# A change to a kernel

A Trainium2 kernel in Tile. Each change is traced through the code before it is run; then its result is given, and at the end why.

## The inputs

From the reference program:

~~~python
D_MODEL = 1024
BATCH = 1
SEQ = 128
DEPTH = 2
DEC_BATCH = 1
DEC_SEQ = 512
PAST_LEN = 128
GRID_W = 64
N_HEADS = 8
KV_HEADS = 2
HEAD_DIM = 64
Q_GROUP = N_HEADS // KV_HEADS
ATTN_WIDTH = N_HEADS * HEAD_DIM
KV_WIDTH = KV_HEADS * HEAD_DIM
WINDOW = 128
BLOCK = 128
AXIS_ROT = HEAD_DIM // 2
ROPE_BASE = 10000.0
LRU_WIDTH = 512
LRU_BLOCKS = 8
LRU_BW = LRU_WIDTH // LRU_BLOCKS
LRU_C = 8.0
CONV_W = 4
CONV_LEFT = 2
FOURIER_WIDTH = 512
FOURIER_GROUPS = 4
FOURIER_GW = FOURIER_WIDTH // FOURIER_GROUPS
D_FF = 2816
N_BRANCH = 3
N_SUB = 3
EPS = 1e-6
NEG = -1e30
IN_WIDTH = ATTN_WIDTH + 2 * KV_WIDTH + 2 * LRU_WIDTH + FOURIER_WIDTH
SPLITS = [ATTN_WIDTH,
          ATTN_WIDTH + KV_WIDTH,
          ATTN_WIDTH + 2 * KV_WIDTH,
          ATTN_WIDTH + 2 * KV_WIDTH + LRU_WIDTH,
          ATTN_WIDTH + 2 * KV_WIDTH + 2 * LRU_WIDTH]
kernel_name = "hybrid_diffusion_prefix_step"
f32 = jnp.float32
~~~

The reference program's inputs, by name, type and shape:

~~~text
x_prompt: float32 [1, 128, 1024]
x_sample: float32 [1, 512, 1024]
c: float32 [1, 1024]
cache_k: float32 [1, 2, 128, 2, 64]
cache_v: float32 [1, 2, 128, 2, 64]
state_lru: float32 [1, 2, 2, 512]
c_ctx: float32 [1024]
w_ada: float32 [2, 1024, 9216]
b_ada: float32 [2, 9216]
norm_w: float32 [2, 3, 1024]
final_norm_w: float32 [1024]
ffn1_wg: float32 [2, 1024, 2816]
ffn1_wu: float32 [2, 1024, 2816]
ffn1_wd: float32 [2, 2816, 1024]
ffn2_wg: float32 [2, 1024, 2816]
ffn2_wu: float32 [2, 1024, 2816]
ffn2_wd: float32 [2, 2816, 1024]
w_in: float32 [2, 1024, 2304]
w_branch_gate: float32 [2, 1024, 3072]
b_branch_gate: float32 [2, 3072]
attn_sink: float32 [2, 8]
w_attn_out: float32 [2, 512, 1024]
conv_w: float32 [2, 4, 512]
conv_b: float32 [2, 512]
lru_wa: float32 [2, 2, 8, 64, 64]
lru_ba: float32 [2, 2, 512]
lru_wi: float32 [2, 2, 8, 64, 64]
lru_bi: float32 [2, 2, 512]
lru_lambda: float32 [2, 2, 512]
w_lru_out: float32 [2, 512, 1024]
w_fourier_out: float32 [2, 512, 1024]
w_o: float32 [2, 1024, 1024]
~~~

## The kernel

This version passes the check below. Parts that the changes do not touch are left out, as marked.

~~~python
from collections import deque
from itertools import chain
import numpy as np
import concourse.bacc as bacc
import concourse.bass as bass
import concourse.tile as tile
from concourse import mybir
from concourse.bass_utils import run_bass_kernel_spmd
F32 = mybir.dt.float32
F32R = mybir.dt.float32r
BF = mybir.dt.bfloat16
AF = mybir.ActivationFunctionType
OP = mybir.AluOpType
AX = mybir.AxisListType
D, DEPTH, SEQ, LS, T, HT = 1024, 2, 128, 512, 640, 320
NK = 8
THIRDS = [(0, 6), (6, 8), (14, 8)]
EPS = 1e-6
XW, CW = 648, 644
PIECES = {0: [(0, 128, 0), (128, 320, 1)], 1: [(320, 640, 1)]}
SEGS = ((0, 0, 128), (131, 128, 512))
_SM = {}
def _sm_layout():
    n = 0
    for name, w in (("bada", DEPTH * 72), ("nw", DEPTH * 24), ("fnw", 8), ("gb", DEPTH * 24), ("cw", DEPTH * 16),
                    ("cb", DEPTH * 4), ("ba", DEPTH * 8), ("bi", DEPTH * 8), ("lam", DEPTH * 8), ("st", DEPTH * 8),
                    ("cT", 16), ("sink", DEPTH * 8)):
        _SM[name] = n
        n += w
    return n
NSM = _sm_layout()
ON_PE = ("PP", "PP", "PV", "PV", "PV", "PV", "PV", "PV")
CVD = 2
WARM = (20, 13, 1, 1, 8)
ON_POOL = (0, 4)
PUMPS = (2, 5)
AHEAD = 4
FILL = 32
NGATE = 2
NTMP = 4
LRU_AT = {"a": {0: 0, 4: 1}, "f": {2: 2, 5: 3}, "r": {}}
WA = [f"WA{i}" for i in range(8)]
MM = 0.147
PROD = 12 * MM
COST = {512: 0.65, 640: 0.78, 1024: 1.22, "sums": 1.3}
def classical(l, s):
    return 6 if (l, s) == (0, 0) else 4
def _plan():
    out = []
    c = lambda *key, w=1024: out.append(("c", key, w))
    for l in range(DEPTH):
        for s in (0, 2):
            if s == 2:
# ... lines 54 to 74 left out
                for d in range(8):
                    c(l, "wo", d)
            for f0, nf in THIRDS:
                n = classical(l, s) if f0 == 0 else 0
                for f in range(f0, f0 + n):
                    c(l, s, "g", f)
                    c(l, s, "u", f)
                for f in range(f0 + n, f0 + nf, 2):
                    out.append(("s", (l, s, "g", f), 1024))
                    out.append(("s", (l, s, "u", f), 1024))
                for d in range(8):
                    c(l, s, "d", f0, d, w=nf * 128)
    return out
PLAN = _plan()
second = lambda key: key[:3] + (key[3] + 1,)
LOADS = [x for kind, key, w in PLAN for x in ([(key, w)] if kind == "c" else [(key, w), (second(key), w)])]
STORED = [k for k, _ in LOADS if k[1] != "ft"]
WROW = {k: i for i, k in enumerate(STORED)}
NPE_ADA = 16
class Core:
    def __init__(self, tc, pools, io):
        self.tc, self.nc, self.io = tc, tc.nc, io
        self.sb, self.ps, self.dr = pools
# ... lines 98 to 108 left out
        self.paced, self.gen, self.t4, self.bg2 = False, None, None, deque()
        self.bg, self.credit = deque(), 0.0
    def t(self, tag, shape, dt=F32, name="t"):
        self.uid += 1
        return self.sb.tile(shape, dt, name=f"{name}_{self.uid}", tag=tag)
    def tmp2(self, dt=F32):
        self.ntmp += 1
        self.odd = None
        return self.t(f"tmp{self.ntmp % NTMP}", [128, 2 * HT], dt, "tmp")
    def tmp(self, w=HT):
        if self.odd is not None:
            t, self.odd = self.odd, None
            return t[:, HT:HT + w]
        t = self.tmp2()
        self.odd = t
        return t[:, :w]
    def pair(self, d):
        t = self.t(f"X{d // 2}", [128, 2, T], F32, "x")
        return [t[:, 0, :], t[:, 1, :]]
    def pump(self, n=99, loads=99):
        nc = self.nc
        while self.n_dma < len(LOADS) and loads:
            if len(self.raw_free) <= (max(0, self.ada_max - len(self.ada_ready)) if self.ada else 0):
                break
            loads -= 1
            key, w = LOADS[self.n_dma]
            tag = self.raw_free.pop(0)
            r = self.t(tag, [128, 1032], F32, "raw")
            self.raw[key] = (r, tag)
            src = self.io["ft"] if key[1] == "ft" else self.io["w"][WROW[key], :, :w]
            nc.sync.dma_start(r[:, :w], src)
            self.n_dma += 1
        self.steps(n)
    def steps(self, n):
        while n > 0 and self.n_split < len(PLAN):
            kind, key, w = PLAN[self.n_split]
            if not (self.one(key, w) if kind == "c" else self.operand(key)):
                return
            self.n_done += 1
            n -= 1
    def arena_for(self, key, name):
        a = self.place(key)
        if a is None:
            return None
        self.free_arenas.remove(a)
        self.arena[name] = a
        return self.t(a, [128, 2, 1032], F32R, "w")
    def one(self, key, w):
        nc = self.nc
        if key not in self.raw:
# ... lines 159 to 165 left out
        def low():
            nc.vector.tensor_tensor(t[:, 1, :w], r[:, :w], t[:, 0, :w].bitcast(F32), op=OP.subtract)
            self.w[key] = t
            self.raw_free.append(tag)
            self.pump(0)
# ... lines 171 to 177 left out
    def operand(self, key):
        nc = self.nc
        k2 = second(key)
        if self.later is not None or key not in self.raw or self.step and k2 not in self.raw:
# ... lines 182 to 184 left out
        L, R = slice(0, 512), slice(512, 1024)
        tt = nc.vector.tensor_tensor
        def split(name, src, w=1024, tag=None):
            if name == "e":
                a = next((a for a in ("WE0", "WE1") if a not in self.arena.values()), None)
                if a is None:
                    return False
                self.arena[key, name] = a
                t = self.t(a, [128, 2, 512], F32R, "w")
            else:
                t = self.arena_for(key, (key, name))
                if t is None:
                    return False
            nc.scalar.activation(t[:, 0, :w], src, AF.Copy)
            def low():
                tt(t[:, 1, :w], src, t[:, 0, :w].bitcast(F32), op=OP.subtract)
                self.w[key, name] = t
                if tag:
                    self.raw_free.append(tag)
            self.bg.append((COST[w], low))
            return True
# ... lines 206 to 224 left out
        else:
            if not split("c", r1[:, :1024], tag=tag1):
                return False
            del self.raw[key], self.raw[k2]
            self.n_split += 1
            self.step = -1
        self.step += 1
        self.pump(0)
        return True
    def place(self, key):
        l, s = key[0], key[1]
# ... lines 236 to 244 left out
        if s == "q":
            free.sort(key=lambda a: a not in WA[4:7])
        elif s == 2:
            free.sort(key=lambda a: a in WA[:4])
        return free[0] if free else None
    def get(self, key):
        while key not in self.w:
            if self.bg and (key in self.arena or self.operand_blocked()):
                self.work()
                continue
            if self.later and key in self.arena:
                self.later.popleft()()
                continue
            n = self.n_done
            self.pump(1)
            assert self.n_done > n, (key, self.free_arenas, self.arena)
        return self.w[key]
    def work(self):
        c, f = self.bg.popleft()
        self.credit -= c
        f()
    def slot(self, cost, time=PROD, ada=0, early=0):
        self.paced = True
        self.credit = min(self.credit + time - cost, time)
        for _ in range(len(self.bg)):
            if self.credit < self.bg[0][0] / 2:
                break
            self.work()
        def mod(n):
            while n > 0 and self.credit > 0 and self.ada_ready:
                self.ada_step(1)
                self.credit -= 2 * COST[1024]
                n -= 1
        mod(early)
        while self.gen and self.credit > 0:
            if not next(self.gen):
                self.gen = None
            self.credit -= 1.35
        while len(self.bg) < 3:
            n = self.n_done
            s = self.n_split < len(PLAN) and PLAN[self.n_split][0] == "s" and self.step in (2, 3)
            if s and self.credit < COST["sums"] / 2:
                break
            self.pump(1)
            if self.n_done == n:
                break
            if s:
                self.credit -= COST["sums"]
        while self.t4 and self.credit > 0.4:
            if next(self.t4, None) is None:
                self.t4 = None
            self.credit -= 0.9
        while self.bg2 and self.credit > self.bg2[0][0] / 2:
            self.work2()
        mod(ada)
        self.paced = False
    def work2(self):
        c, f = self.bg2.popleft()
        self.credit -= c
        f()
    def flush(self):
        while self.gen and next(self.gen):
            pass
        self.gen = None
    def operand_blocked(self):
        if self.n_split == len(PLAN) or PLAN[self.n_split][0] == "c":
            return False
        key = PLAN[self.n_split][1]
        return self.step in (2, 3) and (key, "  ea"[self.step]) not in self.w
    def clear(self):
        while self.bg:
            self.work()
        while self.bg2:
            self.work2()
    def done(self, key):
        del self.w[key]
        a = self.arena.pop(key)
        if not a.startswith("WE"):
            self.free_arenas.append(a)
    def mm3(self, out, wt, c0, x, first, last):
        mm = self.nc.tensor.matmul
        wh, wl = wt[:, 0, c0:c0 + 128], wt[:, 1, c0:c0 + 128]
        mm(out, wh, x[0], start=first, stop=False)
        mm(out, wh, x[1], start=False, stop=False)
        mm(out, wl, x[0], start=False, stop=last)
    def banks(self, n):
        out = [self.ring[(self.nring + i) % len(self.ring)] for i in range(n)]
        self.nring = (self.nring + n) % len(self.ring)
        return out
    def use_banks(self, ring):
        if sorted(ring) != sorted(self.ring):
            self.ring, self.nring = list(ring), 0
    def gemm(self, key, n, rhs, half, c0=0, bank=None):
        wt = self.get(key)
        o = self.bank[self.banks(1)[0] if bank is None else bank][:, :HT]
        for k in range(n):
            hi, lo = rhs(k)
            s = slice(half * HT, half * HT + HT)
            self.mm3(o, wt, c0 + k * 128, (hi[:, s], lo[:, s]), k == 0, k == n - 1)
        return o
    def strassen(self, key, base, post):
        o = [self.bank[base + n][:, :HT] for n in range(4)]
        h0, h1 = slice(0, HT), slice(HT, 2 * HT)
        hs = lambda k, s: (self.hh[k][:, s], self.hl[k][:, s])
        b11, b21 = lambda j: hs(j, h0), lambda j: hs(j + 4, h0)
        b22, t4 = lambda j: hs(j + 4, h1), lambda j: hs(j, h1)
        t = lambda n: lambda j: self.T[n, j]
        prods = (("a", 0, b11, 0), ("b", 0, t(2), 1), ("c", 0, t(3), 2), ("c", 1, t(1), 3),
                 ("a", 1, b21, 0), ("e", 0, t4, 2), ("b", 1, b22, 3))
        for n, (part, c, x, b) in enumerate(prods):
            wt = self.get((key, part))
            if part == "e" and self.t4:
                for _ in self.t4:
                    pass
                self.t4 = None
            for j in range(4):
                c0 = c * 512 + j * 128
                wh, wl = wt[:, 0, c0:c0 + 128], wt[:, 1, c0:c0 + 128]
                xh, xl = x(j)
                for i, (w, v) in enumerate(((wh, xh), (wh, xl), (wl, xh))):
                    self.nc.tensor.matmul(o[b], w, v, start=n < 4 and j + i == 0, stop=j == 3 and i == 2,
                                          skip_group_check=True)
            if n in (3, 4, 5, 6):
                self.done((key, part))
            post[n](o)
    def hr(self, k):
        return self.hh[k], self.hl[k]
    def gemm_h(self, key, half, bank=None):
        return self.gemm(key, NK, self.hr, half, bank=bank)
    def mod(self, l, i, ty, cond, d):
        return self.mods[:, l, ty, cond, i * 8 + d:i * 8 + d + 1]
    def small(self, name, c, n=1):
        b = _SM[name] + c
        return self.sm[:, b:b + n]
    def queue_ada(self, l, i, types):
        for ty in types:
            for d in range(8):
                self.ada.append((l, i, ty, d))
    def ada_load(self):
        while self.ada and self.raw_free and len(self.ada_ready) < self.ada_max:
            l, i, ty, d = self.ada.pop(0)
            tag = self.raw_free.pop(0)
            r = self.t(tag, [128, 1032], F32, "ra")[:, :D]
            self.nc.sync.dma_start(r, self.io["ada"][l * 72 + (i * 3 + ty) * 8 + d])
            self.ada_ready.append((l, i, ty, d, r, tag))
    def ada_step(self, n):
        for _ in range(n):
            self.ada_load()
            if not self.ada_ready:
                return
            l, i, ty, d, r, tag = self.ada_ready.pop(0)
            for c in range(2):
                self.nc.vector.scalar_tensor_tensor(
# ... lines 398 to 403 left out
    def ada_until(self, l, i, ty):
        while any(a[:3] == (l, i, ty) for a in self.ada) or any(a[:3] == (l, i, ty) for a in self.ada_ready):
            self.ada_step(1)
    def fin_ada(self, l, i, ty, d0, n):
        nc = self.nc
        j = (i * 3 + ty) * 8 + d0
        for c in range(2):
            m = self.mods[:, l, ty, c, i * 8 + d0:i * 8 + d0 + n]
            b = self.small("bada", l * 72 + j, n)
            nc.vector.tensor_tensor(m, m, b, op=OP.add)
            if ty == 1:
                nc.vector.scalar_tensor_tensor(m, m, 1.0, self.small("nw", l * 24 + i * 8 + d0, n),
                                               op0=OP.add, op1=OP.mult)
            elif ty == 2:
                nc.vector.tensor_scalar(m, m, 0.5, None, op0=OP.mult)
    def stats(self, d, half):
        nc = self.nc
        s = slice(half * HT, half * HT + HT)
        if d == 0:
            nc.scalar.activation(self.acc[half], self.x[d][:, s], AF.Square)
        else:
            q = self.tmp()
            nc.scalar.activation(q, self.x[d][:, s], AF.Square)
            nc.vector.tensor_tensor(self.acc[half], self.acc[half], q, op=OP.add)
    def accsplit(self, half):
        nc = self.nc
        t = self.tmp2(F32R)
        self.ahi, self.alo = t[:, :HT], t[:, HT:]
        nc.scalar.activation(self.ahi, self.acc[half], AF.Copy)
        nc.vector.tensor_tensor(self.alo, self.acc[half], self.ahi.bitcast(F32), op=OP.subtract)
    def ones_mm(self):
        mm = self.nc.tensor.matmul
        o = self.bank[self.banks(1)[0]][:, :HT]
        mm(o, self.ones, self.ahi, start=True, stop=False)
        mm(o, self.ones, self.alo, start=False, stop=True)
        return o
    def post(self, *sums):
        nc = self.nc
        ms, r0, r1, r2 = ([self.tmp() for _ in sums] for _ in range(4))
        each = [(j, half, o) for j, (half, o) in enumerate(sums)]
        for j, half, o in each:
            nc.vector.tensor_scalar(ms[j], o, 1.0 / D, EPS, op0=OP.mult, op1=OP.add)
        for j, half, o in each:
            nc.scalar.activation(r0[j], o, AF.Abs_reciprocal_sqrt, scale=1.0 / D, bias=self.eps)
        for j, half, o in each:
            nc.vector.tensor_tensor(r1[j], r0[j], r0[j], op=OP.mult)
        for j, half, o in each:
            nc.vector.scalar_tensor_tensor(r2[j], r1[j], -0.5, ms[j], op0=OP.mult, op1=OP.mult)
        for j, half, o in each:
            nc.vector.scalar_tensor_tensor(self.rstd[half], r2[j], 1.5, r0[j], op0=OP.add, op1=OP.mult)
    def hmake(self, l, i, half, ks, pumps=(), low1=None):
        nc = self.nc
        for ty in (0, 1):
            self.ada_until(l, i, ty)
        todo = [(k, h) for k in ks for h in ((half,) if half in (0, 1) else half)]
        hx = {}
        sl = lambda h: slice(h * HT, h * HT + HT)
        def pre(j):
            k, half = todo[j]
            hx[j] = self.tmp()
            nc.gpsimd.tensor_tensor(hx[j], self.x[k][:, sl(half)], self.rstd[half], op=OP.mult)
        def high(j):
            k, half = todo[j]
            h = hx[j]
            for a, b, c in PIECES[half]:
                p = h[:, a - half * HT:b - half * HT]
                if c == 0:
                    nc.scalar.activation(p, p, AF.Identity, bias=self.mod(l, i, 0, c, k), scale=self.mod(l, i, 1, c, k))
                else:
                    nc.vector.tensor_scalar(p, p, self.mod(l, i, 1, c, k), self.mod(l, i, 0, c, k),
                                            op0=OP.mult, op1=OP.add)
            nc.scalar.activation(self.hh[k][:, sl(half)], h, AF.Copy)
        def low(j):
            k, half = todo[j]
            e = low1 if low1 and half else nc.vector
            e.tensor_tensor(self.hl[k][:, sl(half)], hx[j], self.hh[k][:, sl(half)].bitcast(F32), op=OP.subtract)
        n = len(todo)
        for j in range(min(n, 3)):
            pre(j)
        for j in range(n + 1):
            if j < n:
                high(j)
                if j + 3 < n:
                    pre(j + 3)
            if j:
                low(j - 1)
                while self.later:
                    self.later.popleft()()
                if j - 1 in pumps:
                    self.later = deque()
                    self.pump(1)
        self.later = None
    def yout(self, half, ks):
        nc = self.nc
        for k in ks:
            y = self.tmp()
            s = slice(half * HT, half * HT + HT)
            nc.vector.scalar_tensor_tensor(y, self.x[k][:, s], self.small("fnw", k), self.rstd[half],
                                           op0=OP.mult, op1=OP.mult)
            nc.sync.dma_start(self.io["y"][k, :, s], y)
    def xadd(self, l, i, d, half, o):
        nc = self.nc
        for a, b, c in PIECES[half]:
            nc.vector.scalar_tensor_tensor(self.x[d][:, a:b], o[:, a - half * HT:b - half * HT],
                                           self.mod(l, i, 2, c, d), self.x[d][:, a:b], op0=OP.mult, op1=OP.add)
    def tail(self, l, i, key, n, rhs, ahead):
        nc = self.nc
        self.ada_until(l, i, 2)
        nxt = (l, i + 1) if i < 2 else (l + 1, 0)
        fin = nxt[0] == DEPTH
        if not fin:
            for ty in (0, 1):
                self.ada_until(*nxt, ty)
        def prod(d, half):
            o = self.gemm(key(d), n, rhs, half)
            if half == 1:
                self.done(key(d))
            return o
        def evac(d, half, o):
            self.xadd(l, i, d, half, o)
            self.stats(d, half)
        def unit(d, half):
            evac(d, half, prod(d, half))
        def h(half, ks):
            if fin:
                self.yout(half, ks)
            else:
                self.hmake(nxt[0], nxt[1], half, ks, PUMPS)
        nc.scalar.activation(self.warm, self.one1, AF.Abs_reciprocal_sqrt)
        for d in range(ahead):
            unit(d, 0)
            self.pump(1)
        for d in range(8 - ahead):
            unit(d, 1)
            self.pump(1)
            unit(d + ahead, 0)
        self.accsplit(0)
        last = [(8 - ahead, prod(8 - ahead, 1))]
        self.post((0, self.ones_mm()))
        for d in range(9 - ahead, 8):
            last.append((d, prod(d, 1)))
        h(0, range(8))
        if fin:
            self.finish(l, i, last)
            return
        for d, o in last:
            evac(d, 1, o)
        self.accsplit(1)
        self.pump(2)
    def finish(self, l, i, last):
        nc = self.nc
        mm = nc.tensor.matmul
        s = slice(HT, 2 * HT)
        x = [t[:, s] for t in self.x]
        qs = []
        def square(d):
            qs.append(self.tmp())
            nc.scalar.activation(qs[-1], x[d], AF.Square)
        def scale(d):
            nc.scalar.activation(x[d], x[d], AF.Copy, scale=self.small("fnw", d))
        add = lambda: nc.vector.tensor_tensor(self.acc[1], self.acc[1], qs.pop(0), op=OP.add)
        for d in range(8 - len(last)):
            scale(d)
        for n, (d, o) in enumerate(last):
            if d == 7:
                add()
            self.xadd(l, i, d, 1, o)
            if d == 7:
                self.accsplit(1)
            square(d)
            if 0 < n and d < 7:
                add()
        o = self.bank[self.banks(1)[0]][:, :HT]
        mm(o, self.ones, self.ahi, start=True, stop=False)
        mm(o, self.ones, self.alo, start=False, stop=False)
        mm(o, self.ones.bitcast(F32), qs[0], start=False, stop=True)
        self.post((1, o))
        for d in range(8 - len(last), 8):
            scale(d)
        for d in range(8):
            y = self.tmp()
            e = nc.gpsimd if d in ON_POOL else nc.vector
            e.tensor_tensor(y, x[d], self.rstd[1], op=OP.mult)
            (nc.scalar if d in ON_POOL else nc.sync).dma_start(self.io["y"][d, :, s], y)
    def group(self, keys, half):
        wts = [self.get(k) for k in keys]
        os = [self.bank[b][:, :HT] for b in self.banks(len(keys))]
        s = slice(half * HT, half * HT + HT)
        for k in range(NK):
            for wt, o in zip(wts, os):
                self.mm3(o, wt, k * 128, (self.hh[k][:, s], self.hl[k][:, s]), k == 0, k == NK - 1)
        if half == 1:
            for k in keys:
                self.done(k)
        return os
    def norm1(self, l, i):
        self.post((1, self.ones_mm()))
        self.hmake(l, i, 1, range(8))
    def second_half(self, l, i):
        nc = self.nc
# ... lines 604 to 609 left out
        def mul(k):
            nc.vector.tensor_tensor(self.xf[k], self.x[k][:, s], self.rstd[1], op=OP.mult)
            nc.scalar.activation(self.xf[k], self.xf[k], AF.Identity, bias=self.mod(l, i, 0, 1, k),
                                 scale=self.mod(l, i, 1, 1, k))
            nc.scalar.activation(self.hh[k][:, s], self.xf[k], AF.Copy)
        def low(k):
            nc.vector.tensor_tensor(self.hl[k][:, s], self.xf[k], self.hh[k][:, s].bitcast(F32), op=OP.subtract)
# ... lines 617 to 621 left out
    def whole(self):
        t = [self.t(f"RA{6 + n}", [128, 2 * XW], F32, "xf") for n in range(2)]
        self.xf = [t[k // 4][:, k % 4 * HT:k % 4 * HT + HT] for k in range(8)]
    def sums(self, again):
# ... lines 626 to 629 left out
        if again:
            self.whole()
            for k in (0, 4, 1, 5, 2, 6, 3, 7):
                tt(self.xf[k], f(self.hh[k][:, h1]), f(self.hl[k][:, h1]), op=OP.add)
                if k >= 4:
                    yield True
        assert all(a in self.free_arenas for a in WA[4:])
        tiles = []
# ... lines 638 to 640 left out
        self.T = {}
        for n, (t, j) in enumerate((t, j) for t in (2, 3, 1) for j in range(4)):
            x = tiles[n // 3][:, n % 3]
            self.T[t, j] = x[:, 0, :], x[:, 1, :]
        def split(dst, src):
            nc.scalar.activation(dst[0], src, AF.Copy)
            return lambda: tt(dst[1], src, f(dst[0]), op=OP.subtract)
        lows = []
        for j in range(4):
            x12, x22 = self.xf[j], self.xf[j + 4]
# ... lines 651 to 653 left out
            new = [split(self.T[1, j], t1)]
            yield True
            tt(x12, x22, x12, op=OP.subtract)
            new.append(split(self.T[3, j], x12))
            tt(x22, x22, t1, op=OP.subtract)
            new.append(split(self.T[2, j], x22))
            yield True
            for z in lows:
                z()
            lows = new
            yield True
        for z in lows:
            z()
        yield True
        for j in range(4):
            x22 = self.xf[j + 4]
            tt(x22, f(self.hh[j + 4][:, h0]), x22, op=OP.subtract)
            tt(x22, x22, f(self.hl[j + 4][:, h0]), op=OP.add)
            yield True
        yield False
        lows = []
        for j in range(4):
            dst = self.hh[j][:, h1], self.hl[j][:, h1]
            new = split(dst, self.xf[j + 4])
            for z in lows:
                z()
            lows = [new]
            yield True
        lows[0]()
    def ffn(self, l, i, first=None):
        nc = self.nc
        hid = {}
        def hidden(f):
            r = f - f0
            if r not in hid:
                hid[r] = self.t(f"RA{r}", [128, 2, XW], F32R, "hid")
            return hid[r]
        def evac(f, half, og, ou, pump=1):
            h = hidden(f)
            s = slice(half * HT, half * HT + HT)
            sg, hd = self.tmp(), self.tmp()
            nc.scalar.activation(sg, og, AF.Silu)
            nc.vector.tensor_tensor(hd, ou, sg, op=OP.mult)
            nc.scalar.activation(h[:, 0, s], hd, AF.Copy)
            low = lambda: nc.vector.tensor_tensor(h[:, 1, s], hd, h[:, 0, s].bitcast(F32), op=OP.subtract)
            if pump is None:
                self.bg.appendleft((0.47, low))
                return
            self.pump(pump)
            low()
        def unit(f, half, pump=1):
            og = self.gemm_h((l, i, "g", f), half)
            ou = self.gemm_h((l, i, "u", f), half)
            if half == 1:
                self.done((l, i, "g", f))
                self.done((l, i, "u", f))
            evac(f, half, og, ou, pump)
        def pair(f):
            tt = nc.vector.tensor_tensor
            lo, hi = slice(0, HT), slice(HT, 2 * HT)
            gate, up = [], []
            side = self.slot
            def finish(n):
                tt(up[n], up[n], gate[n], op=OP.mult)
                h = hidden(f + n)
                nc.scalar.activation(h[:, 0, :T], up[n], AF.Copy)
                self.bg2.append((COST[T], lambda: tt(h[:, 1, :T], up[n], h[:, 0, :T].bitcast(F32), op=OP.subtract)))
            def posts(x, isup):
                U, V = x[0][:, hi], x[1][:, hi]
                def p0(o):
                    nc.scalar.activation(U, o[0], AF.Copy)
                    side(0.0)
                def p1(o):
                    tt(U, U, o[1], op=OP.add)
                    side(0.47)
                def p2(o):
                    tt(V, U, o[2], op=OP.add)
                    side(0.47)
                def p3(o):
                    tt(V, V, o[3], op=OP.add)
                    side(0.47)
                def p4(o):
                    nc.scalar.activation(x[0][:, lo], o[0], AF.Copy if isup else AF.Silu)
                    side(0.0)
                def p5(o):
                    tt(x[1][:, lo], U, o[2], op=OP.add)
                    if isup:
                        finish(1)
                    else:
                        nc.scalar.activation(x[1], x[1], AF.Silu)
                    side(0.47 + COST[T] * isup)
                def p6(o):
                    tt(U, U, o[3], op=OP.add)
                    if isup:
                        finish(0)
                    else:
                        nc.scalar.activation(U, U, AF.Silu)
                    side(0.47 + COST[T] * isup)
# ... lines 752 to 758 left out
        for f0, nf in THIRDS:
            hid.clear()
            n = classical(l, i) if f0 == 0 else 0
            if f0 == 0:
                keys = [(l, i, a, f) for f in (0, 1) for a in "gu"]
                if first:
                    os = first(keys)
                    for f in (0, 1):
                        for half in range(2):
                            if (f, half) == (1, 1):
                                os.append(self.gemm_h(keys[3], 1))
                            evac(f, half, os[2 * f + 4 * half], os[2 * f + 4 * half + 1])
                    for k in keys:
                        self.done(k)
                    self.pump(2)
                    sums = self.sums(True)
                    for f in range(2, n):
                        if f == 3:
                            self.gen = sums
                        for half in range(2):
                            unit(f, half, None)
                            self.slot(0.5, 6 * NK * MM, 1, 1)
                else:
                    os = self.group(keys[:2], 0)
                    self.pump(1)
                    evac(0, 0, os[0], os[1], pump=0)
                    nc.scalar.activation(self.warm, self.one1, AF.Abs_reciprocal_sqrt)
                    self.second_half(l, i)
                    unit(1, 0, pump=1)
                    os = self.group(keys[:2], 1)
                    self.pump(1)
                    sums = self.gen = self.sums(False)
                    evac(0, 1, os[0], os[1], None)
                    self.slot(1.0, 6 * NK * MM)
                    unit(1, 1, None)
                    self.slot(0.5, 6 * NK * MM)
                    for f in range(2, n):
                        for half in range(2):
                            unit(f, half, None)
                            self.slot(0.5, 6 * NK * MM)
                if n < nf:
                    self.flush()
                    self.t4 = sums
            for f in range(f0 + n, f0 + nf, 2):
                pair(f)
            self.clear()
            if f0 == THIRDS[-1][0]:
                self.free_arenas += WA[4:]
            self.use_banks(range(8))
            rhs = lambda k: (hid[k][:, 0, :T], hid[k][:, 1, :T])
            key = lambda d: (l, i, "d", f0, d)
            if f0 == THIRDS[-1][0]:
                self.tail(l, i, key, nf, rhs, AHEAD)
                return
            self.ada_until(l, i, 2)
            self.ada_max = 2
            if f0 and first:
                self.bg.extend((0.2, lambda f=f: f()) for f in self.softplus())
            for d in range(8):
                for half in range(2):
                    o = self.gemm(key(d), nf, rhs, half)
                    if half == 1:
                        self.done(key(d))
                    self.xadd(l, i, d, half, o)
                    if d == 7 and half == 1:
                        self.ada_max = 1
                    self.slot(0.65 if half == 0 else 0.5, 3 * nf * MM, 1)
            if n == nf:
                self.flush()
                self.t4 = sums
    def mixer(self, l):
        nc, tc = self.nc, self.tc
        bank = self.bank
# ... lines 832 to 837 left out
        if "WA7" in self.free_arenas:
            self.free_arenas.remove("WA7")
        assert "WA7" not in self.arena.values()
        kraw = self.t("WA7", [128, 2064], F32, "kraw")
        vraw = kvr[:, :T]
        cos, sin = kvr[:, T:T + LS], rtmp[:, 1, :LS]
        keys = [(l, "q", "k"), (l, "q", 0)]
        def kevac(half, o):
            if half == 0:
                nc.scalar.activation(kraw[:, 0:320], o, AF.Copy)
            else:
                nc.scalar.activation(kraw[:, 320:384], o[:, :64], AF.Copy)
                nc.scalar.activation(kraw[:, 512:768], o[:, 64:320], AF.Copy)
        q = [None] * 4
        def take():
            a = next(a for a in WA[4:7] if a in self.free_arenas)
            self.free_arenas.remove(a)
            return a
# ... lines 856 to 860 left out
        def rope1(t):
            if t == "k":
                nc.vector.stream_shuffle(kraw[:, 896:896 + 640], kraw[:, 128:768], swap)
                nc.vector.tensor_tensor(sk, sk, seg(sin), op=OP.mult)
                nc.gpsimd.tensor_tensor(rk, rk, seg(cos), op=OP.mult)
                return
            r, s = qr[t][:, 128:640], sh[t % 2]
            nc.vector.stream_shuffle(s, r, swap)
            nc.vector.tensor_tensor(s, s, sin, op=OP.mult)
            nc.gpsimd.tensor_tensor(r, r, cos, op=OP.mult)
        def rope2(t):
            if t == "k":
                nc.vector.tensor_tensor(rk, rk, sk, op=OP.add)
                nc.scalar.activation(kt[:, 0, :768], kraw[:, :768], AF.Copy)
                return
            r = qr[t][:, 128:640]
            q[t] = self.t(f"RA{t}", [128, 2, XW], F32R, "q")
            nc.vector.tensor_tensor(r, r, sh[t % 2], op=OP.add)
            nc.scalar.activation(q[t][:, 0, :T], qr[t], AF.Copy)
        def rope3(t):
            if t == "k":
                nc.vector.tensor_tensor(kt[:, 1, :768], kraw[:, :768], kt[:, 0, :768].bitcast(F32), op=OP.subtract)
            else:
                nc.vector.tensor_tensor(q[t][:, 1, :T], qr[t], q[t][:, 0, :T].bitcast(F32), op=OP.subtract)
        for half in range(2):
# ... lines 886 to 900 left out
            for t in ("v", 1, 2, 3):
# ... lines 902 to 913 left out
                if half == 0 and t == 1:
                    self.norm1(l, 1)
                    spill = [self.dr.tile([128, T], F32, name=f"spill{l}_{d}") for d in range(8)]
# ... lines 917 to 921 left out
        V = self.t(take(), [128, 2064], F32, "vx")[:, :768].rearrange("p (a b) -> p a b", a=6)
# ... lines 923 to 952 left out
            def square():
                nonlocal a
                a = self.tmp()
                nc.scalar.activation(a, y, AF.Square, scale=0.044715 ** 0.5)
            def cubic():
                nc.vector.scalar_tensor_tensor(a, a, 1.0, y, op0=OP.add, op1=OP.mult)
# ... lines 959 to 999 left out
        def fill(n):
            for _ in range(n):
                if next(fil, self) is self:
                    return
# ... lines 1004 to 1013 left out
        slots = [w7[:, i, :1024] for i in range(2)] + [self.t(x, [128, 2 * T], F32, "pt")[:, :1024] for x in ("X0", "X1")]
        slots = [x.rearrange("p (c q) -> p c q", c=4) for x in slots]
        self.use_banks((0, 1))
        LOW, UPP = self.masks[:, 0:128], self.masks[:, 128:256]
# ... lines 1018 to 1026 left out
        def s1(pair):
            n = units[pair[0]][0]
            qc, kc, kv, masks = blocks[n]
            N = 128 * len(kv)
# ... lines 1031 to 1054 left out
            nc.scalar.activation(e, e, AF.Exp)
        def sums(pair):
            n, h = units[pair[0]]
            e, z = (sm[:, n % 2, i, h:h + 5:4] for i in (3, 2))
            nc.vector.tensor_tensor(e, e, z, op=OP.add)
            nc.vector.reciprocal(e, e)
        def norm(pair):
            for u in pair:
                n, h = units[u]
                w = pt_[:, u % 4, :128 * len(blocks[n][2])]
                nc.scalar.activation(w, w, AF.Copy, scale=sm[:, n % 2, 3, h:h + 1])
        def slot(u):
            return slots[(u // 4 * 2 + u % 2) % 4], slice(u // 2 % 2 * 128, u // 2 % 2 * 128 + 128)
        def s2(u):
            kv = blocks[units[u][0]][2]
            N = 128 * len(kv)
            o = bank[4 + u % 2]
            for c in range(len(kv)):
                nc.tensor.transpose(o[:, c * 128:c * 128 + 128], pt_[:, u % 4, c * 128:c * 128 + 128], self.ident)
            pt, cols = slot(u)
            o = o[:, :N].rearrange("p (c q) -> p c q", q=128)
            nc.scalar.activation(pt[:, :len(kv), cols], o, AF.Copy)
        def s3(u):
            n, h = units[u]
            kv = blocks[n][2]
            for c, v in enumerate(kv):
                for g in range(2):
                    mm(bank[6 + n % 2][64 * g:64 * g + 64, h * 128:h * 128 + 256], V[:, v, 64 * g:64 * g + 64],
                       slot(u + g)[0][:, c, :], start=c == 0, stop=c == len(kv) - 1)
        def s4(n):
            qc = blocks[n][0]
            o = bank[6 + n % 2]
            for t in range(4):
                nc.scalar.activation(q[t][:, 0, qc:qc + 128], o[:, t * 128:t * 128 + 128], AF.Copy)
            for t in range(4):
                nc.vector.tensor_tensor(q[t][:, 1, qc:qc + 128], o[:, t * 128:t * 128 + 128],
                                        q[t][:, 0, qc:qc + 128].bitcast(F32), op=OP.subtract)
        NU = len(units)
# ... lines 1093 to 1120 left out
        def lru(j):
            L = [self.t(f"WA{4 + a}", [128, 3, CW], F32, "lru") for a in range(2)]
            L = [x[:, b, :] for x in L for b in range(3)]
            XH = self.t("WA6", [128, 2, CW], F32R, "xh")
# ... lines 1125 to 1132 left out
            for dr in range(2):
# ... lines 1134 to 1155 left out
                for n, (pc, t0, ln) in enumerate(SEGS):
                    A, B, H = a[:, pc:pc + ln], u[:, pc:pc + ln], hd[:, pc:pc + ln]
                    if dr:
                        A, B, H = A[:, ::-1], B[:, ::-1], H[:, ::-1]
# ... lines 1160 to 1176 left out
        def merge_out(d):
            if d not in merged:
                if d < 4:
                    m = self.t(f"RA{d}", [128, 2, XW], F32R, "mg")
                    merged[d] = m[:, 0, :T], m[:, 1, :T]
                else:
                    if not spare:
                        for a in WA[4:7]:
                            m = self.t(a, [128, 3, T], F32R, "mg")
                            spare.extend(m[:, i, :] for i in range(3))
                    merged[d] = spare.pop(0), spare.pop(0)
            return merged[d]
        def step():
            while side:
                if next(side[0], self) is self:
                    side.pop(0)
                    continue
                return
        def drain():
            while side:
                step()
        def gate_pair(b, d, after=None):
            for half in range(2):
                if (d, half) in gates:
                    continue
                for _ in gate(b, d, half):
                    pass
                if after:
                    next(after, None)
                step()
        def merge(b, rhs, after=None):
# ... lines 1208 to 1259 left out
        CC, SC, CP, SP_, ALT = fc[:, 0:128], fc[:, 128:256], fc[:, 256:384], fc[:, 384:512], fc[:, 512:770]
# ... lines 1261 to 1265 left out
        def fold(g, half, o):
            X = xfr[g % 2]
            nc.scalar.activation(X[:, half_s(half)], o, AF.Copy)
            if half == 1:
                E, O = eo[g % 2][:, :256], eo[g % 2][:, 256:]
                nc.vector.tensor_copy(E[:, 0:1], X[:, 128:129])
                nc.vector.tensor_copy(O[:, 0:1], X[:, 128:129])
                rev = X[:, 385:640][:, ::-1]
                nc.vector.tensor_tensor(E[:, 1:256], X[:, 129:384], rev, op=OP.add)
                nc.vector.tensor_tensor(O[:, 1:256], X[:, 129:384], rev, op=OP.subtract)
        def four1(g):
            X = xfr[g % 2]
            E, O = eo[g % 2][:, :256], eo[g % 2][:, 256:]
# ... lines 1279 to 1290 left out
        def four2(g):
            ft = self.get((l, "ft", 0))
            Th, Tl = f5[:, g % 2, 0, :], f5[:, g % 2, 1, :]
            P, Q, R = bank[6][:, 0:258], bank[7][:, 0:258], bank[6][:, 384:512]
# ... lines 1295 to 1312 left out
        def xf(g):
            for half in range(2):
                o = self.gemm_h((l, "xf", g), half)
                fold(g, half, o)
                if half == 1:
                    self.done((l, "xf", g))
                self.pump(1)
# ... lines 1320 to 1328 left out
        def rest():
            four2(2)
            four1(3)
            yield
            four2(3)
            self.done((l, "ft", 0))
            self.free_arenas.append("WA7")
            yield
# ... lines 1337 to 1340 left out
    def start(self):
        nc, io = self.nc, self.io
        S = self.sb
        self.sm = S.tile([128, NSM], F32, name="small")
        nc.sync.dma_start(self.sm, io["small"])
        self.hh = [S.tile([128, T], F32R, name=f"hh{k}") for k in range(8)]
        self.hl = [S.tile([128, T], F32R, name=f"hl{k}") for k in range(8)]
        self.bank = [self.ps.tile([128, 512], F32, name=f"bank{i}") for i in range(8)]
        acc = S.tile([128, T], F32, name="acc")
        self.acc = [acc[:, :HT], acc[:, HT:]]
        self.rstd = [S.tile([128, HT], F32, name=f"rstd{i}") for i in range(2)]
        self.mods = S.tile([128, DEPTH, 3, 2, 24], F32, name="mods")
        self.sto = S.tile([128, DEPTH * 8], F32, name="sto")
        self.att = S.tile([128, 2, 4, 8], F32, name="att")
        self.ident = S.tile([128, 128], F32, name="ident")
        self.identb = S.tile([128, 128], BF, name="identb")
        self.masks = S.tile([128, 256], BF, name="masks")
        self.ones = S.tile([128, 128], F32R, name="ones")
        self.nsink = S.tile([128, DEPTH * 8], F32, name="nsink")
        self.hgb = S.tile([128, DEPTH * 24], F32, name="hgb")
        self.csp = S.tile([128, 3, DEPTH * 8], F32, name="csp")
        self.one1 = S.tile([128, 1], F32, name="one1")
        self.warm = S.tile([128, 1], F32, name="warm")
        nc.vector.memset(self.one1, 1.0)
        self.eps = S.tile([128, 1], F32, name='eps')
        nc.vector.memset(self.eps, EPS)
        self.wk = S.tile([128, 6, DEPTH * 8], F32, name="wk")
        sc = S.tile([128, 8, 2], F32, name="sc")
        self.junk = acc.bitcast(BF)[:, :D]
        j32 = S.tile([128, 128], F32, name="one")
        self.free_arenas = WA[:6] + WA[7:]
        bank = self.bank
# ... lines 1373 to 1375 left out
        def load(d, types=(0, 1)):
            for ty in types:
                r = self.t(f"RA{(2 * d + ty) % 8}", [128, 2 * XW], F32, "an")
                nc.sync.dma_start(r[:, :D], io["adan"][2 * d + ty] if on_pe(ty, d) else io["ada"][ty * 8 + d])
                chunks[d, ty] = r
# ... lines 1381 to 1395 left out
        load(3)
        def warm(n, alone=True):
            for _ in range(n):
                mm(bank[6][:, :256], self.masks[:, :128], self.masks, start=alone, stop=alone)
# ... lines 1400 to 1405 left out
        self.rows = S.tile([128, 2, D], F32, name="rows")
# ... lines 1407 to 1411 left out
        def ada_pe(d, types=(0, 1), w=0):
            for ty in types:
                if on_pe(ty, d):
                    o = bank[3 if d == 1 else 7][:, 4 * d + 2 * ty:4 * d + 2 * ty + 2]
                    for k in range(8):
                        mm(o, chunks[d, ty][:, k * 128:k * 128 + 128], sc[:, k, :], start=k == 0, stop=k == 7)
                        warm(w)
                        yield
# ... lines 1420 to 1432 left out
        for half in range(2):
# ... lines 1434 to 1507 left out
    def softplus(self):
        nc = self.nc
        todo = []
        class Later:
            def __init__(self, e):
                self.e = e
            def __getattr__(self, name):
                return lambda *a, **k: todo.append(lambda: getattr(self.e, name)(*a, **k))
        v, act = Later(nc.vector), Later(nc.scalar)
        wk = self.wk
        lam = self.small("lam", 0, DEPTH * 8)
        u, e, d, s, s2, p = (wk[:, i, :] for i in range(6))
        v.scalar_tensor_tensor(u, lam, -1.0, lam, op0=OP.mult, op1=OP.max)
        act.activation(e, u, AF.Tanh, scale=1.0 / 32)
        v.tensor_scalar(d, e, 1.0, None, op0=OP.add)
        v.reciprocal(d, d)
        v.tensor_scalar(e, e, -1.0, 1.0, op0=OP.mult, op1=OP.add)
        v.tensor_tensor(e, e, d, op=OP.mult)
        for _ in range(4):
            v.tensor_tensor(e, e, e, op=OP.mult)
        v.tensor_scalar(d, e, 2.0, None, op0=OP.add)
        v.reciprocal(d, d)
        v.tensor_tensor(s, e, d, op=OP.mult)
        v.tensor_tensor(s2, s, s, op=OP.mult)
        v.tensor_scalar(p, s2, 1.0 / 19, None, op0=OP.mult)
        for k in range(8, 0, -1):
            v.scalar_tensor_tensor(p, p, 1.0 / (2 * k + 1), s2, op0=OP.add, op1=OP.mult)
        v.scalar_tensor_tensor(p, p, 1.0, s, op0=OP.add, op1=OP.mult)
        v.tensor_scalar(d, lam, -1.0, 0.0, op0=OP.mult, op1=OP.max)
        v.tensor_scalar(d, d, 4.0, None, op0=OP.mult)
        v.scalar_tensor_tensor(s, p, 8.0, d, op0=OP.mult, op1=OP.add)
        for i, c in enumerate((-2.0, -4.0, 2.0)):
            v.tensor_scalar(self.csp[:, i, :], s, c, None, op0=OP.mult)
        return todo
    def run(self):
        first = self.start()
        for l in range(DEPTH):
            self.ffn(l, 0, first)
            first = None
            self.mixer(l)
            self.ffn(l, 2)
        assert not self.ada and not self.ada_ready
        self.nc.sync.dma_start(self.io["st"], self.sto)
def tables():
# ... lines 1552 to 1557 left out
    ax, j, hi = p // 32, p % 16, (p % 32) // 16
    C = cos[ax, :, j]
    S = sin[ax, :, j] * np.where(hi, 1.0, -1.0)[:, None].astype(np.float32)
# ... lines 1561 to 1570 left out
def prepare(inputs):
# ... lines 1572 to 1577 left out
    def tile_(w, m):
        c = w[:, m * 128:m * 128 + 128]
        return c.reshape(-1, 128, 128).transpose(1, 0, 2).reshape(128, -1)
    W = np.zeros((len(STORED), 128, 1024), np.float32)
# ... lines 1582 to 1594 left out
    for key, row in WROW.items():
        l = key[0]
        if key[1] in (0, 2):
# ... lines 1598 to 1612 left out
        elif key[1] in ("xr", "yr", "xf"):
# ... lines 1614 to 1630 left out
    def put(name, v):
        sm[:, _SM[name]:_SM[name] + v.shape[1]] = v
# ... lines 1633 to 1649 left out
OUTS = {"y": (8, 128, T), "nk": (DEPTH, 128, 128), "nv": (DEPTH, 128, 128), "st": (128, DEPTH * 8)}
def build(tc, **io):
    with tc.tile_pool(name="sb", bufs=1) as sb, \
            tc.tile_pool(name="ps", bufs=1, space=bass.MemoryType.PSUM) as ps, \
            tc.tile_pool(name="dr", bufs=1, space=bass.MemoryType.DRAM) as dr, tc.manual_schedule():
        Core(tc, (sb, ps, dr), io).run()
def finish(r):
    y = r["y"].reshape(D, T).T
    nk = r["nk"].reshape(DEPTH, 2, 64, SEQ).transpose(0, 3, 1, 2)[None]
    nv = r["nv"].reshape(DEPTH, 2, 64, SEQ).transpose(0, 3, 1, 2)[None]
    st = r["st"].reshape(128, DEPTH, 2, 4).transpose(1, 2, 3, 0).reshape(1, DEPTH, 2, 512)
    f = np.ascontiguousarray
    return f(y[None, :SEQ]), f(y[None, SEQ:]), f(nk), f(nv), f(st)
def kernel(**inputs):
    nc = bacc.Bacc("TRN2", target_bir_lowering=False, num_devices=1, dynamic_dma_scratch_size=1024)
    arrays = prepare(inputs)
    io = {n: nc.dram_tensor(n, a.shape, F32, kind="ExternalInput").ap() for n, a in arrays.items()}
    for n, s in OUTS.items():
        io[n] = nc.dram_tensor(n, s, F32, kind="ExternalOutput").ap()
    with tile.TileContext(nc) as tc:
        build(tc, **io)
    r = run_bass_kernel_spmd(nc, [arrays], core_ids=[0]).results[0]
    return finish(r)
~~~

## The check

Each version is built for the chip and then run in the instruction-level simulator with its race detector on. The run must end, and the outputs must be finite and agree with the reference within bounds. A version can fail by a data race, a semaphore race, a deadlock, NaN or inf, wrong values, a read of memory that it has not written, or a refusal by the build. The simulator fills memory that was never written with NaN and refuses most reads of bytes that still belong to an earlier tile. Tile gives a tile its slot at its first write; tiles of one tag take their slots in the order in which the code first writes them, while other ready work may be reordered; a deadlock over slots is found when the kernel is built.

## Change 1, to the kernel above

~~~diff
--- before.py
+++ after.py
@@ -33,7 +33,8 @@
 CVD = 2
 WARM = (20, 13, 1, 1, 8)
 ON_POOL = (0, 4)
-PUMPS = (2, 5)
+LAST_AT = 1
+PUMPS = (4, 6)
 AHEAD = 4
 FILL = 32
 NGATE = 2
@@ -276,24 +277,28 @@
                 self.credit -= 2 * COST[1024]
                 n -= 1
         mod(early)
-        while self.gen and self.credit > 0:
-            if not next(self.gen):
-                self.gen = None
-            self.credit -= 1.35
-        while len(self.bg) < 3:
-            n = self.n_done
-            s = self.n_split < len(PLAN) and PLAN[self.n_split][0] == "s" and self.step in (2, 3)
-            if s and self.credit < COST["sums"] / 2:
-                break
-            self.pump(1)
-            if self.n_done == n:
-                break
-            if s:
-                self.credit -= COST["sums"]
+        more = True
+        while more:
+            more = False
+            if self.gen and self.credit > 0:
+                more = next(self.gen)
+                if not more:
+                    self.gen = None
+                self.credit -= 1.35
+            if len(self.bg) < 3:
+                n = self.n_done
+                s = self.n_split < len(PLAN) and PLAN[self.n_split][0] == "s" and self.step in (2, 3)
+                if s and self.credit < COST["sums"] / 2:
+                    continue
+                self.pump(1)
+                if self.n_done > n:
+                    more = True
+                    if s:
+                        self.credit -= COST["sums"]
         while self.t4 and self.credit > 0.4:
             if next(self.t4, None) is None:
                 self.t4 = None
-            self.credit -= 0.9
+            self.credit -= 1.35
         while self.bg2 and self.credit > self.bg2[0][0] / 2:
             self.work2()
         mod(ada)
@@ -334,13 +339,15 @@
     def use_banks(self, ring):
         if sorted(ring) != sorted(self.ring):
             self.ring, self.nring = list(ring), 0
-    def gemm(self, key, n, rhs, half, c0=0, bank=None):
+    def gemm(self, key, n, rhs, half, c0=0, bank=None, stop=True, more=None):
         wt = self.get(key)
-        o = self.bank[self.banks(1)[0] if bank is None else bank][:, :HT]
-        for k in range(n):
+        o = more
+        if more is None:
+            o = self.bank[self.banks(1)[0] if bank is None else bank][:, :HT]
+        for k in range(n) if more is None else (n - 2, n - 1):
             hi, lo = rhs(k)
             s = slice(half * HT, half * HT + HT)
-            self.mm3(o, wt, c0 + k * 128, (hi[:, s], lo[:, s]), k == 0, k == n - 1)
+            self.mm3(o, wt, c0 + k * 128, (hi[:, s], lo[:, s]), k == 0, stop and k == n - 1)
         return o
     def strassen(self, key, base, post):
         o = [self.bank[base + n][:, :HT] for n in range(4)]
@@ -451,7 +458,7 @@
             nc.vector.scalar_tensor_tensor(r2[j], r1[j], -0.5, ms[j], op0=OP.mult, op1=OP.mult)
         for j, half, o in each:
             nc.vector.scalar_tensor_tensor(self.rstd[half], r2[j], 1.5, r0[j], op0=OP.add, op1=OP.mult)
-    def hmake(self, l, i, half, ks, pumps=(), low1=None):
+    def hmake(self, l, i, half, ks, pumps=(), low1=None, at={}):
         nc = self.nc
         for ty in (0, 1):
             self.ada_until(l, i, ty)
@@ -489,6 +496,8 @@
                 low(j - 1)
                 while self.later:
                     self.later.popleft()()
+                for f in at.get(j - 1, ()):
+                    f()
                 if j - 1 in pumps:
                     self.later = deque()
                     self.pump(1)
@@ -542,12 +551,15 @@
         self.post((0, self.ones_mm()))
         for d in range(9 - ahead, 8):
             last.append((d, prod(d, 1)))
-        h(0, range(8))
         if fin:
+            h(0, range(8))
             self.finish(l, i, last)
             return
-        for d, o in last:
-            evac(d, 1, o)
+        n = len(last)
+        at = {}
+        for j, (d, o) in enumerate(last):
+            at.setdefault(min(6, LAST_AT + 4 - n + j), []).append(lambda d=d, o=o: evac(d, 1, o))
+        self.hmake(nxt[0], nxt[1], 0, range(8), PUMPS, at=at)
         self.accsplit(1)
         self.pump(2)
     def finish(self, l, i, last):
@@ -665,14 +677,12 @@
         for z in lows:
             z()
         yield True
+        yield False
+        lows = []
         for j in range(4):
             x22 = self.xf[j + 4]
             tt(x22, f(self.hh[j + 4][:, h0]), x22, op=OP.subtract)
             tt(x22, x22, f(self.hl[j + 4][:, h0]), op=OP.add)
-            yield True
-        yield False
-        lows = []
-        for j in range(4):
             dst = self.hh[j][:, h1], self.hl[j][:, h1]
             new = split(dst, self.xf[j + 4])
             for z in lows:
@@ -814,9 +824,10 @@
             self.ada_max = 2
             if f0 and first:
                 self.bg.extend((0.2, lambda f=f: f()) for f in self.softplus())
+            lead = [self.gemm(key(0), nf - 2, rhs, half, stop=False) for half in range(2)]
             for d in range(8):
                 for half in range(2):
-                    o = self.gemm(key(d), nf, rhs, half)
+                    o = self.gemm(key(d), nf, rhs, half, more=lead.pop(0) if lead else None)
                     if half == 1:
                         self.done(key(d))
                     self.xadd(l, i, d, half, o)
~~~

### Trace

1. The hunks, in order.
   - Constants: `LAST_AT = 1` is new and `PUMPS` goes from (2, 5) to (4, 6).
   - `slot`: generator steps and `pump(1)` alternate in one `while more` loop. The charge per `t4` step becomes 1.35.
   - `gemm`: new `stop` and `more`. A call can leave a PSUM group open after `n` blocks, and another can add blocks n-2 and n-1 to it.
   - `hmake`: new `at`, callbacks run after `low(j - 1)`.
   - `tail`: the last half-1 evacuations move inside `hmake` of half 0 (`x`, `acc[1]`, `tmp` tags).
   - `sums`: the two subtract/add operations on `x22` move behind `yield False` (tags RA6 and RA7, `hh`, `hl`).
   - `ffn`: `lead` opens the groups of d = 0 for both halves.

2. `slot`: can the loop spin? A generator step costs 1.35 and needs `credit > 0`, so its share ends. A pump sets `more` only when `n_done` rose. The `continue` leaves `more` as the generator set it, so with no generator it is False and the loop ends. `next(self.gen)` cannot run off the end, because `sums` yields False first and `gen` is then set to None. The loop terminates.

3. `slot`: can a pump now take an arena that `sums` needs? The generator asserts `all(a in self.free_arenas for a in WA[4:])`. With `sums(False)` the assert comes in the first `next`, and the loop still calls the generator ahead of any pump. With `sums(True)`, four yields (k = 4, 5, 6, 7) precede it, so pumps fit in between.
   The old loop also stopped there once credit ran out. At f = 3 credit is at most 7.06, the queued lows cost up to 1.22 each and `mod(early)` 2.44, so it could have one to three steps left and then pump. What protects those arenas is in `place`, partly left out. The printed lines show no certain failure, so this stays a small risk.

4. `gemm` and `lead`: flags for nf = 6. The lead call runs k = 0..3, with `start` at k = 0 only and `stop and k == n - 1` False throughout. The later call has n = 6 and `more` set, so it runs k = 4, 5 with no start, and stop at k = 5. With nf = 8 it is 0..5, then 6, 7. Every block is used once.
   Two open groups use two successive banks of `use_banks(range(8))`. The Trainium skill says a first matmul clears bits for one 2 KiB bank only, so the second start does not clear the first's partial sum. The d = 0 pass pops both in order, half 0 then half 1, before d = 1 takes a bank. `done(key(0))` comes after the half-1 matmuls.

5. `lead` inputs: are `hid` lows written? `self.clear()` runs both `bg` and `bg2` before the rhs is formed, and the softplus entries added to `bg` do not touch `hid`. `get(key(0))` is called at the same place in the stream as the old first `gemm`. Closed by `clear()`.

6. `sums`: is the postponed `x22` work done before its readers? After `flush`, `self.t4 = sums` holds the remainder. Product "e" reads `t4 = hs(j, h1)`, and `strassen` exhausts `self.t4` ahead of those matmuls. `b22` reads `hh[4..7]`, while the generator writes `hh[0..3]` in h1, so they do not meet.

7. `sums`: can `xf` be overwritten while postponed? It lives in RA6 and RA7. `hidden` takes those tags only for r = 6, 7. In the first third r is at most 5. With six classical units, the next third starts at r = 0, and its first gate product drains `t4` before any `hidden`. The operands `hh[j + 4][:, h0]` and `hl` keep their values until the next norm. The old and new arithmetic per j is identical, and the final `lows[0]()` remains. Closed by the drain at "e".

8. `tail`, data: half-0 `hmake` reads `x[k][:, 0:320]` and `rstd[0]`. `evac(d, 1, o)` writes `x[d][:, 320:640]` and `acc[1]`. The ranges are disjoint. `junk` aliases `acc`, so an `ada_step` would spoil the sum, but `tail` finishes both types with `ada_until` before its first unit and the `hmake` call finds nothing left. The lambdas bind `d=d, o=o`. The products keep their own banks, and no matmul is issued inside `hmake`.

9. `at` keys with AHEAD = 4: `last` is d = 4, 5, 6, 7, n = 4, keys 1, 2, 3, 4. The loop reaches j-1 = 0..7, so all four run, in the old order, before `accsplit(1)`. More than five entries would give a negative key and lose an evacuation. The printed caller passes AHEAD; the mixer's call is in left-out lines, so its `ahead` is not known.

10. `tmp` rotation is the sharp question: each evac takes one half tile while up to five `hx` halves are live, with four tags of two halves. `accsplit` clears `odd`, and `post` takes four halves, so `hmake` starts even if the intervening gets take none. Call its tiles P0, P1, and so on.
    - h0, h1 in P0; h2 and, at j = 0, h3 in P1.
    - j = 1, 2: h4, h5 in P2. After low(1), q4 opens P3.
    - j = 3: h6 fills P3. After low(2), q5 opens P4 on P0's tag; h0 and h1 were last read by low(0) and low(1).
    - j = 4: h7 fills P4. After low(3), q6 opens P5 on P1's tag; h2 and h3 are finished.
    - j = 5: after low(4), q7 fills P5.
    - After `hmake`, `accsplit(1)` opens P6 on P2's tag; low(5) is past.

    No tile is replaced before its last read.

11. Step 10 assumed an even start. With one spare half: h0 in P0, h1 and h2 in P1, h3 and h4 in P2, h5 and q4 in P3. Then h6 and q5 open P4 on P0's tag, and h7 and q6 open P5 on P1's tag at j = 4, after low(2). q7 opens P6 on P2's tag after low(4). This is also in order.

12. `PUMPS = (4, 6)`: the pump after low(4) comes at j = 5 and its deferred work drains at j = 6. The pump at j = 7 drains at j = 8, the last trip. `operand` refuses while `later` is not None, so only `one` can run there; its body is partly left out. Nothing stays in `later` when it is set to None.

13. Weighing. The riskiest new access is the `stats` tmp inside `hmake`; low(3) before q6 closes it for four entries. The `t4` delay is closed by the drain at "e", and the open groups by separate banks. Left over are the mixer's `ahead` and `place`, neither shown to fail. The forecast is a pass.

Verdict before the run: it passes the check (chance of passing: 85 in 100).

### Result

The version passed the check.

## Why change 1 passed

A near version deadlocked:

~~~text
DeadlockException: Deadlock detected!
Tile raw_333_4657 (needed by I-4658, InstDMACopy from kernel.py::140) is waiting for a slot of tag 'raw4' of pool 'sb' (bufs=1); all of that tag's slots are held by raw_312_4277.
Tile tmp_331_4647 (needed by I-4648, InstActivation from kernel.py::439) is waiting for a slot of tag 'tmp2' of pool 'sb' (bufs=1); all of that tag's slots are held by tmp_327_4610.
If the tiles on a line above must be live at the same time, raise bufs= for their tag or give some of them another tag.
  line 1680, in kernel: with tile.TileContext(nc) as tc:
~~~

From that version to this one:

~~~diff
--- before.py
+++ after.py
@@ -560,6 +560,6 @@
         for j, (d, o) in enumerate(last):
             at.setdefault(min(6, LAST_AT + 4 - n + j), []).append(lambda d=d, o=o: evac(d, 1, o))
-        at[max(at)].append(lambda: self.accsplit(1))
         self.hmake(nxt[0], nxt[1], 0, range(8), PUMPS, at=at)
+        self.accsplit(1)
         self.pump(2)
     def finish(self, l, i, last):
~~~

The tight place is the `tmp` rotation in `tail`: `hmake` now runs four `evac` calls between its steps, each taking one half tile, while four tags hold two halves each.

From an even start the tiles are P0 (h0, h1), P1 (h2, h3), P2 (h4, h5), P3 (q4, h6), P4 (q5, h7), P5 (q6, q7). The next tile reuses P2's tag, and h5 in P2 is read until `low(5)`. In this version `self.accsplit(1)` comes after `self.hmake(...)`, so `low(5)` is already written.

The near version appended `accsplit(1)` to `at[max(at)]`, key 4, so it ran after `low(4)` and before `low(5)`. Its message fits: the InstActivation needing tmp_331 is the `Copy` in `accsplit`, by line count, and tmp_331 is four tiles after tmp_327, the P2 place of that rotation. That activation waits for the release of h5's tile. `low(5)` is queued on the vector engine behind the subtract in `accsplit`, which needs that activation's output. The raw4 wait is likely a follow-on.

The rule: with bufs=1, a tag's slot frees only when the earlier tile's last use is done.

On a chip. No chip run of this version is shown, and a pass in the simulator leaves that open.

The trace in hindsight. The forecast was right. Step 10 decided it: it counted P0 to P6 and put `accsplit(1)` on P2's tag with "low(5) is past", which is the point where the near version deadlocks. Step 13 ranked the `stats` tile and `low(3)` before q6 as the riskiest; that ordering holds, but the near version deadlocks at `accsplit`. Step 11 stops before `accsplit`: from an odd start it opens P7 on P3's tag, again h5's. The pass settles the doubts left open in steps 3, 9 and 12 for this build: `place`, the mixer's `ahead` and `one` rest on left-out lines and caused no failure here.

To carry over. When work that takes rotating temporary tiles moves into a pipelined loop, number the tiles in code order and check that each reuse of a tag comes after the last read of its earlier tile, including a full-tile take just after the loop.
